# A change to a kernel

A Trainium2 kernel in raw Bass. Each change is traced through the code before it is run; then its result is given, and at the end why.

## The inputs

From the reference program:

~~~python
D_MODEL = 1024
BATCH = 1
SEQ = 256
DEPTH = 1
HEAD_DIM = 64
DIL_GROUPS = ((128, 1), (512, 4), (2048, 16))
DIL_HEADS = 4
DIL_WIDTH = len(DIL_GROUPS) * DIL_HEADS * HEAD_DIM
DIL_OUT = DIL_HEADS * HEAD_DIM
SWA_Q_HEADS = 16
SWA_KV_HEADS = 2
SWA_REP = SWA_Q_HEADS // SWA_KV_HEADS
SWA_WINDOW = 128
SWA_Q_WIDTH = SWA_Q_HEADS * HEAD_DIM
SWA_KV_WIDTH = SWA_KV_HEADS * HEAD_DIM
N_ALIBI_HEADS = SWA_Q_HEADS + len(DIL_GROUPS) * DIL_HEADS
ATTN_BLOCK = 128
SPLIT_SIZES = (DIL_WIDTH, DIL_WIDTH, DIL_WIDTH, SWA_Q_WIDTH, SWA_KV_WIDTH, SWA_KV_WIDTH, D_MODEL, D_MODEL)
SPLIT_POINTS = tuple(sum(SPLIT_SIZES[:i + 1]) for i in range(len(SPLIT_SIZES) - 1))
IN_COLS = sum(SPLIT_SIZES)
N_EXPERTS = 32
TOP_K = 4
D_FF = 1024
SWIGLU_LIMIT = 7.0
SWIGLU_ALPHA = 1.702
MOE_BLOCK = 128
LN_EPS = 1e-5
DEEPNORM_ALPHA = (2 * DEPTH) ** 0.25
DEEPNORM_BETA = (8 * DEPTH) ** -0.25
NEG_INF = -1e30
DEPTH_2 = 2
GRID_W = 64
CTX_LEN = 256
N_MIXERS = 2
CHUNK = 128
A_HEADS = 8
def setup_inputs(seed=0):
    out = dict(first_inputs(seed))
    for name, value in second_inputs(seed + 1).items():
        if name != "x":
            out[name + "_2"] = value
    return out
def setup_inputs(seed=0):
    import zlib
    import numpy as np
    out = dict(_drawn_inputs(seed))
    spreads = {}
    factors = {'sinks': 4.695,
     'b_gate': 6.561,
     'b_up': 8.0,
     'b_down': 4.538,
     'ctx_2': 4.363,
     'c_ctx_2': 5.753,
     'b_mod_2': 4.662,
     'a_norm_g_2': 27.799,
     'a_norm_b_2': 30.034,
     'a_b_s_2': 35.668,
     'b_w_gate_2': 4.322,
     'b_gate_bias_2': 8.0,
     'b_gn_g_2': 64.0}
    for name, (base, spread) in spreads.items():
        noise = np.random.default_rng([zlib.crc32(name.encode()), seed]).standard_normal(out[name].shape)
        drawn = base * np.exp(spread * noise) if base else spread * noise
        out[name] = __import__('jax').numpy.asarray(drawn.astype(out[name].dtype))
    for name, factor in factors.items():
        out[name] = (out[name] * factor).astype(out[name].dtype)
    return out
~~~

## The kernel

This version passes the check below. Parts that the changes do not touch are left out, as marked.

~~~python
from contextlib import ExitStack
import numpy as np
import concourse.bass as bass
from concourse import mybir
F32 = mybir.dt.float32
U32 = mybir.dt.uint32
I32 = mybir.dt.int32
ALU = mybir.AluOpType
ACT = mybir.ActivationFunctionType
AX = mybir.AxisListType
P = 128
D = 1024
KT = D // P
T = 256
TT = T // P
HD = 64
# ... lines 17 to 19 left out
SLOPES = [float(np.float32(2.0 ** (-8.0 * (h + 1) / N_SLOPES))) for h in range(N_SLOPES)]
# ... lines 21 to 25 left out
NE, TOPK, SLOTS = 32, 4, 64
# ... lines 27 to 30 left out
PH, PK, NKEY = 8, 16, 128
GH, DK, DV, RANK, TAU = 4, 128, 256, 16, 16.0
CH = 64
LOWEST = -3.0e38
SLOT = KT * 512
NSLOT = 6
class Marks:
    def __init__(self, nc, ctx):
        self.nc, self.ctx, self.sems, self.n, self.spare = nc, ctx, {}, {}, []
# ... lines 40 to 47 left out
            def _(sp):
                for name in names:
                    sp.sem_clear(self.sems[name])
# ... lines 51 to 53 left out
    def up(self, ins, name, by=1):
        ins.then_inc(self(name), by)
        self.n[name] = self.n.get(name, 0) + by
        return self.n[name]
class Chain:
    def __init__(self, marks, eng, name):
        self.marks, self.eng, self.name = marks, eng, name
    def __call__(self, ins, name=None):
        name = name or self.name
        value = self.marks.up(ins, name)
        self.eng.wait_ge(self.marks(name), value)
class Banks:
    def __init__(self, marks):
        self.marks, self.used = marks, [0] * 8
    def plan(self, names, banks):
        table = {}
        for i, name in enumerate(names):
            bank = banks[i % len(banks)]
            table[name] = (bank, self.used[bank])
            self.used[bank] += 1
        return table
    def wait_free(self, pe, where):
        bank, nth = where
        if nth:
            pe.wait_ge(self.marks(f"bank_free{bank}"), nth)
    def fill(self, ins, where):
        ins.then_inc(self.marks(f"bank_full{where[0]}"), 1)
    def wait_full(self, eng, where):
        eng.wait_ge(self.marks(f"bank_full{where[0]}"), where[1] + 1)
    def free(self, ins, where):
        ins.then_inc(self.marks(f"bank_free{where[0]}"), 1)
    def free_chained(self, eng, ins, where):
        ins.then_inc(self.marks(f"bank_free{where[0]}"), 1)
        eng.wait_ge(self.marks(f"bank_free{where[0]}"), where[1] + 1)
class Ring:
    def __init__(self, marks, mem, chunks):
        self.marks, self.mem, self.chunks, self.sent = marks, mem, chunks, 0
        self.at = {}
        for n, (name, _, _) in enumerate(chunks):
            self.at.setdefault(name, n)
    def load(self, sp, end):
        for n in range(self.sent, min(end, len(self.chunks))):
            slot, nth = n % NSLOT, n // NSLOT
            _, src, size = self.chunks[n]
            if nth:
                sp.wait_ge(self.marks(f"chunk_used{slot}"), nth)
            sp.dma_start(self.mem[:, slot, 0:size], src).then_inc(self.marks(f"chunk_in{slot}"), 16)
        self.sent = max(self.sent, min(end, len(self.chunks)))
    def upto(self, name, count):
        return self.at[name] + count + NSLOT
    def wait(self, pe, name, i=0):
        n = self.at[name] + i
        pe.wait_ge(self.marks(f"chunk_in{n % NSLOT}"), 16 * (n // NSLOT + 1))
        return self.mem[:, n % NSLOT, :].rearrange("p (k j) -> p k j", k=KT)
    def used(self, ins, name, i=0):
        ins.then_inc(self.marks(f"chunk_used{(self.at[name] + i) % NSLOT}"), 1)
def products(nc, out, pairs):
    for i, (lhs, rhs) in enumerate(pairs):
        last = nc.tensor.matmul(out, lhs, rhs, start=i == 0, stop=i == len(pairs) - 1)
    return last
class Memory:
    def __init__(self, nc, ctx):
        def sb(name, shape, dtype=F32):
            return ctx.enter_context(nc.sbuf_tensor("sb_" + name, shape, dtype))
        self.ring = sb("ring", [P, NSLOT, SLOT])
        self.arena = sb("arena", [P, 16384])
# ... lines 120 to 127 stand in the diff
        self.act = sb("act", [P, PK])
        self.stats = sb("stats", [P, 64])
        self.count = sb("count", [1, 2], I32)
        self.norms, self.rows_sent = 0, 0
        self.ps = ctx.enter_context(nc.psum_tensor("ps", [P, 8, 512], F32))
    def const(self, name):
        a, n = CONST_AT[name]
        return self.consts[:, a:a + n]
    def part(self, start, *dims):
        size = int(np.prod(dims))
        flat = self.arena[:, start:start + size]
        names = "abcd"[:len(dims)]
        if len(dims) == 1:
            return flat
        return flat.rearrange(f"p ({' '.join(names)}) -> p {' '.join(names)}",
                              **{n: d for n, d in zip(names, dims)})
def constants():
    j, i = np.arange(P)[:, None], np.arange(P)[None, :]
    same = (j // CH) == (i // CH)
    parts = {
# ... lines 148 to 165 left out
    for block, (at, nk) in enumerate(((0, 128), (128, 256))):
# ... lines 167 to 172 left out
def attention(nc, d, m, M, banks, ring):
# ... lines 174 to 181 left out
    sc = rows[:, 2048:2048 + 2 * 772].rearrange("p (u c) -> p u c", u=2)
    spare = m.X[:, 2:4, :].rearrange("p a b -> p (a b)")
    dist = spare[:, 0:1536].rearrange("p (k c) -> p k c", k=4)
    sinks = spare[:, 1536:1552]
    X = m.X
# ... lines 187 to 197 left out
    with nc.Block() as block:
        @block.sync
        def _(sp):
            sp.dma_start(xT, d["xT"]).then_inc(M("xT_in"), 16)
            ring.load(sp, 2)
            sp.dma_start(m.consts[:, :], d["consts"]).then_inc(M("consts_in"), 16)
            sp.dma_start(dist, d["dist"]).then_inc(M("dist_in"), 16)
            sp.dma_start(sinks, d["sinks"].to_broadcast([P, 16])).then_inc(M("dist_in"), 16)
            sp.dma_start(X[:, 0:TT, :], d["x"].rearrange("(t p) c -> p t c", p=P)).then_inc(M("x_in"), 16)
            ring.load(sp, ring.upto("w_out", 2))
        @block.tensor
        def _(pe):
# ... lines 210 to 252 left out
            def scores(u):
# ... lines 254 to 258 left out
                for g in range(blocks(units[u])[0]):
                    if kind == "dil":
                        rows_ = slice((h % 2) * HD, (h % 2) * HD + HD)
                        qt, kt = Q_A + 2 * g + h // 2, K_A + 2 * g + h // 2
                    else:
                        rows_ = slice(g * HD, (g + 1) * HD)
# ... lines 265 to 274 left out
            for u, unit in enumerate(units):
# ... lines 276 to 293 left out
                for g in range(n_seg):
                    for kb in range(nb):
                        i = g * nb + kb
                        if kind == "dil":
                            rows_ = slice((h % 2) * HD, (h % 2) * HD + HD)
                            col, start, stop = g * 256 + h * HD, i == 0, i == n_seg * nb - 1
                        else:
                            rows_ = slice(g * HD, (g + 1) * HD)
# ... lines 302 to 324 left out
            for i in range(4):
                half, t = i // 2, i % 2
# ... lines 327 to 386 left out
        def _(dve):
            step = Chain(M, dve, "dve_step")
            dve.wait_ge(M("dist_in"), 32)
            def biased(u):
# ... lines 391 to 398 left out
                for g in range(n_seg):
                    if kind == "dil":
                        kindd, slope, col, src = 1 + g, SLOPES[16 + 4 * g + h], g * nk, g * nk
# ... lines 402 to 447 left out
            for i in range(KT):
                where = gm["m", i]
                banks.wait_full(dve, where)
                ins = nc.vector.tensor_tensor(tmp, m.ps[:, where[0], :].rearrange("p (a b) -> p a b", a=2), both[:, :, i, :], ALU.mult)
# ... lines 452 to 466 left out
def norm_dve(nc, dve, step, m, M, x, n, out=None):
# ... lines 468 to 484 left out
    for i, src in enumerate(sources):
# ... lines 486 to 497 left out
        self.top = m.part(4704, TT, 8)
        self.top_i = m.part(4720, TT, 8)
        self.top_at = m.arena[:, 4736:4744].bitcast(U32)
        self.exp = m.part(4752, 8)
        self.gatesT = m.part(4800, T)
        self.total = m.part(5056, NE + 2)
# ... lines 504 to 516 left out
        self.select = m.part(3072, SLOTS)
def route(nc, d, m, M, banks, ring):
# ... lines 519 to 523 left out
    with nc.Block() as block:
        @block.sync
        def _(sp):
            load_rows(sp, M, m, [d["lns"][i:i + 1, :] for i in range(4)])
            for dst, src in ((x.router, d["router_w"]), (x.router_b[0:1, :], d["router_b"]), (x.b_gate[0:NE, :], d["b_gate"]),
                             (x.b_up[0:NE, :], d["b_up"]), (x.b_down[0:NE, :], d["b_down"])):
                sp.dma_start(dst, src).then_inc(M("router_in"), 16)
            ring.load(sp, ring.at["moe"] + NSLOT)
# ... lines 532 to 581 left out
        def _(dve):
# ... lines 583 to 590 left out
            for t in range(TT):
# ... lines 592 to 594 left out
                top = x.top[:, t, :]
# ... lines 596 to 615 left out
            for t in range(TT):
                where = small["place", t]
                banks.wait_full(dve, where)
                ins = nc.vector.tensor_tensor(x.place[:, t, 0:NE], m.ps[:, where[0], 0:NE], x.chosen[:, t, :], ALU.mult)
# ... lines 620 to 629 left out
def moe(nc, d, m, M, banks, ring):
# ... lines 631 to 639 left out
    more = range(1, PASSES)
    def name(base, p):
        return base if p == 0 else base + "_more"
    def at(p, e, base=0):
# ... lines 644 to 650 left out
    def overflow(eng, body):
        count = eng.value_load(m.count[0:1, 0:1], min_val=0, max_val=T)
# ... lines 653 to 655 left out
    with nc.Block() as block:
# ... lines 657 to 778 left out
        def _(dve):
            step = Chain(M, dve, "dve_step")
            iota = m.const("iota")
# ... lines 782 to 787 left out
            def select(p, e):
                nc.vector.tensor_copy(x.select[0:NE, :], m.const("ident")[0:NE, bass.ds(e, 1)].to_broadcast([NE, SLOTS]))\
                    .then_inc(M(name("select_ready", p)), 1)
# ... lines 791 to 795 left out
            def one_pass(p):
# ... lines 797 to 807 left out
                with dve.Fori(0, NE) as e:
# ... lines 809 to 817 left out
                    nc.vector.tensor_tensor(x.g, x.g, x.sig, ALU.mult).then_inc(M(name("gs_ready", p)), 1)
# ... lines 819 to 828 left out
            for t in range(TT):
                X = m.X[:, t, :]
# ... lines 831 to 835 left out
SHIFT1, SCALE1, GATE1, SHIFT2, SCALE2, GATE2 = range(6)
def modulations(nc, d, m, M, banks, ring):
    bias = m.part(0, 2, 6 * D)
    c = m.H[:, 0, 0:KT * 2].rearrange("p (k s) -> p k s", k=KT)
    sc = m.H[:, 0, 16:16 + KT * 2].rearrange("p (k s) -> p k s", k=KT)
    stage = m.H[0:2, 1:4, :].rearrange("p a (b c) -> p (a b) c", b=2)
    n_stage = 6
    groups = [(layer, n) for layer in range(2) for n in range(12)]
    plan = banks.plan(groups, [0, 1, 2, 3])
    with nc.Block() as block:
        @block.sync
        def _(sp):
            sp.dma_start(c, d["c"]).then_inc(M("c_in"), 16)
            sp.dma_start(bias[0:1, :, :], d["b_mod"].rearrange("(o l) n -> o l n", o=1)).then_inc(M("c_in"), 16)
            sp.dma_start(m.X[:, 2:4, :], d["ctx"].rearrange("(t p) c -> p t c", p=P)).then_inc(M("ctx_in"), 16)
            for layer in range(2):
                for n in range(12):
# ... lines 853 to 855 left out
                    sp.dma_start(d["mod"][layer, :, n * 512:(n + 1) * 512], stage[:, i % n_stage, :]).then_inc(M(f"mod_out{i % n_stage}"), 16)
            for i in range(n_stage):
                sp.wait_ge(M(f"mod_out{i}"), 16 * (len(groups) // n_stage))
            sp.wait_ge(M("ctx_in"), 16)
        @block.tensor
        def _(pe):
            pe.wait_ge(M("c_in"), 32)
            pe.wait_ge(M("silu_c"), 1)
            for layer, n in groups:
                w = ring.wait(pe, "w_mod0", 12 * layer + n)
                where = plan[layer, n]
                banks.wait_free(pe, where)
                pairs = [(m.const("ones")[0:1, 0:2], bias[0:1, layer, n * 512:(n + 1) * 512])]
                pairs += [(sc[:, k, :], w[:, k, :]) for k in range(KT)]
# ... lines 870 to 879 stand in the diff
            nc.scalar.activation(sc, c, ACT.Silu).then_inc(M("silu_c"), 1)
            for i, (layer, n) in enumerate(groups):
                where = plan[layer, n]
                banks.wait_full(act, where)
                if i >= n_stage:
                    act.wait_ge(M(f"mod_out{i % n_stage}"), 16 * (i // n_stage))
                ins = nc.scalar.activation(stage[:, i % n_stage, :], m.ps[0:2, where[0], :], ACT.Copy,
                                           bias=1.0 if n // 2 in (SCALE1, SCALE2) else 0.0)
                banks.free_chained(act, ins, where)
                act.sem_inc(M("mod_staged"), 1)
def mod_row(d, layer, stream, which):
    return d["mod"][layer, stream:stream + 1, which * D:(which + 1) * D]
def modulate(nc, d, m, M, banks, ring, layer, scale, shift, tiles):
    hT = m.part(0, KT, tiles * P)
    plan = banks.plan([(t, n) for t in range(tiles) for n in range(2)], list(range(8)))
    base = M.n.get("h_ready_now", 0)
    with nc.Block() as block:
# ... lines 897 to 902 stand in the diff
            dve.wait_ge(M("rows_in"), m.rows_sent)
            for t in range(tiles):
                step(nc.vector.tensor_tensor(m.H[:, t, :], m.X[:, t, :], row(m, 2 * (t // 2)), ALU.mult))
                step(nc.vector.tensor_tensor(m.H[:, t, :], m.H[:, t, :], row(m, 2 * (t // 2) + 1), ALU.add), "h_ready_now")
        @block.tensor
        def _(pe):
            for t in range(tiles):
                pe.wait_ge(M("h_ready_now"), base + t + 1)
                for n in range(2):
                    where = plan[t, n]
                    banks.wait_free(pe, where)
                    for k in range(4):
                        last = nc.tensor.transpose(m.ps[:, where[0], k * P:(k + 1) * P],
                                                   m.H[:, t, (4 * n + k) * P:(4 * n + k + 1) * P], m.const("ident"))
                    banks.fill(last, where)
        @block.scalar
        def _(act):
            for t in range(tiles):
                for n in range(2):
                    where = plan[t, n]
                    banks.wait_full(act, where)
                    ins = nc.scalar.activation(hT[:, 4 * n:4 * n + 4, t * P:(t + 1) * P],
                                               m.ps[:, where[0], :].rearrange("p (k c) -> p k c", k=4), ACT.Copy)
                    banks.free(ins, where)
def residual(nc, d, m, M, banks, sums, layer, gate, which, tiles, out=None):
# ... lines 928 to 931 left out
    with nc.Block() as block:
        @block.sync
        def _(sp):
            load_rows(sp, M, m, [mod_row(d, layer, 0, gate), mod_row(d, layer, tiles // 2 - 1, gate),
                                 d["ln_g"][2 * layer + which:2 * layer + which + 1, :], d["ln_b"][2 * layer + which:2 * layer + which + 1, :]])
            if out is not None:
                view = out.rearrange("a (t p) c -> p (a t) c", p=P)
                for t in range(tiles):
                    sp.wait_ge(M("x_done"), base + t + 1)
                    sp.dma_start(view[:, t, :], m.X[:, t, :]).then_inc(M("stored"), 16)
                sp.wait_ge(M("stored"), 16 * tiles)
        @block.scalar
        def _(act):
            for t in range(tiles):
                norm_act(nc, act, m, M, n0 + t + 1)
        @block.vector
        def _(dve):
            step = Chain(M, dve, "dve_step")
            dve.wait_ge(M("rows_in"), m.rows_sent)
            for t in range(tiles):
                X = m.X[:, t, :]
                for n in range(2):
                    where = sums[t, n]
                    banks.wait_full(dve, where)
                    half = slice(n * 512, (n + 1) * 512)
                    ins = nc.vector.tensor_tensor(tmp[:, half], m.ps[:, where[0], :], row(m, t // 2)[:, half], ALU.mult)
# ... lines 958 to 962 left out
def chunk_mlp(nc, d, m, M, banks, ring):
    tiles = 4
# ... lines 965 to 972 left out
    z = banks.plan([(n, t) for n in range(4) for t in range(tiles)], list(range(8)))
    mixed = banks.plan([(t, n) for t in range(tiles) for n in range(2)], list(range(8)))
    turned = banks.plan([(t, n) for t in range(tiles) for n in range(2)], list(range(8)))
    sums = banks.plan([(t, n) for t in range(tiles) for n in range(2)], list(range(8)))
    with nc.Block() as block:
        @block.sync
        def _(sp):
# ... lines 980 to 986 stand in the diff
                w = ring.wait(pe, "a_w_in", n)
                for t in range(tiles):
                    where = z[n, t]
                    banks.wait_free(pe, where)
                    last = products(nc, m.ps[:, where[0], :], [(hT[:, k, t * P:(t + 1) * P], w[:, k, :]) for k in range(KT)])
                    banks.fill(last, where)
                pe.wait_ge(M(f"bank_full{where[0]}"), where[1] + 1)
                pe.sem_inc(M(f"chunk_used{(ring.at['a_w_in'] + n) % NSLOT}"), 1)
            pe.wait_ge(M("mlp_in"), 32)
            for t in range(tiles):
                pe.wait_ge(M("v_normed"), t + 1)
                for n in range(2):
                    where = mixed[t, n]
                    banks.wait_free(pe, where)
                    for k in range(4):
                        head = 4 * n + k
# ... lines 1003 to 1015 left out
            for n in range(2):
                w = ring.wait(pe, "a_w_out", n)
# ... lines 1018 to 1023 left out
                pe.sem_inc(M(f"chunk_used{(ring.at['a_w_out'] + n) % NSLOT}"), 1)
        @block.scalar
        def _(act):
            def gelu(n, t):
# ... lines 1028 to 1031 left out
                act.sem_inc(M("z_ready"), 1)
# ... lines 1033 to 1040 left out
            for t in range(tiles):
                for n in range(2):
# ... lines 1043 to 1047 left out
                    act.sem_inc(M("gatedT_ready"), 1)
        @block.vector
        def _(dve):
# ... lines 1051 to 1053 left out
            for t in range(tiles):
# ... lines 1055 to 1058 left out
                step(nc.vector.tensor_tensor(V, V, row(m, 1), ALU.add), "v_normed")
            for t in range(tiles):
                dve.wait_ge(M("z_ready"), 3 * tiles + t + 1)
                for n in range(2):
                    where = mixed[t, n]
                    banks.wait_full(dve, where)
                    half = slice(n * 512, (n + 1) * 512)
                    bias = b_s[:, 4 * n:4 * n + 4].rearrange("p (h c) -> p h c", c=1).to_broadcast([P, 4, P])
                    ins = nc.vector.tensor_tensor(tmp[:, half].rearrange("p (h c) -> p h c", h=4),
                                                  m.ps[:, where[0], :].rearrange("p (h c) -> p h c", h=4), bias, ALU.add)
# ... lines 1069 to 1101 stand in the diff
                if h % 4 == 0:
                    w = ring.wait(pe, f"w_q{layer}", h // 4)
                where = q["q", h]
                banks.wait_free(pe, where)
                j = h % 4
                last = products(nc, m.ps[:, where[0], 0:tok], [(w[:, k, j * P:(j + 1) * P], hT[:, k, :]) for k in range(KT)])
                banks.fill(last, where)
# ... lines 1109 to 1126 stand in the diff
                where = q["q", h]
                banks.wait_full(act, where)
# ... lines 1129 to 1192 stand in the diff
    v_buf = [m.part((BUFS + b) * D, D) for b in range(BUFS)]
    cur = [m.cur_idx[:, 0:PK], m.cur_idx[:, PK:2 * PK]]
    sums = banks.plan([(t, n) for t in range(tiles) for n in range(2)], list(range(2 * tiles)))
    pairs = PH // 2
    slots = PH * PK
    with nc.Block() as block:
        @block.gpsimd
        def _(pool):
            for t in range(tiles):
                with pool.Fori(0, pairs) as i:
                    for hh in range(2):
                        done = i * 2 * PK + ((first + t) * slots + hh * PK)
                        pool.wait_ge(M("idx_ready"), i * 2 + ((first + t) * PH + layer + hh + 1))
                        for lot in range(PK // LOT):
                            for table, bufs, free, arrived in ((d[f"u{layer}"], u_buf, "u_free", "u_in"),
                                                               (d[f"v{layer}"], v_buf, "v_free", "v_in")):
                                for j in range(LOT):
                                    k = lot * LOT + j
                                    b = k % BUFS
                                    pool.wait_ge(M(free), done + k + 1)
                                    pool.sem_inc(M("gather_ticket"), 1)
                                    pool.indirect_dma_start(bufs[b], None, table, bass.IndirectOffsetOnAxis(cur[hh][:, k:k + 1], 0))\
                                        .then_inc(M(f"{arrived}{b}"), 16)
        @block.vector
        def _(dve):
            def arrivals(t, i, hh, k):
# ... lines 1219 to 1228 stand in the diff
                            dve.wait_ge(M(f"u_in{b}"), arrivals(t, i, hh, k))
                            nc.vector.scalar_tensor_tensor(out=u_buf[b], in0=u_buf[b], scalar=1.0, in1=m.H[:, t, :], op0=ALU.mult,
                                                           op1=ALU.mult, accum_out=m.dots[:, k:k + 1]).then_inc(M("u_free"), 1)
                            if k % LOT == LOT - 1:
# ... lines 1233 to 1249 stand in the diff
                                act.wait_ge(M("u_free"), i * 2 * PK + (n + LOT + BUFS))
                                a = slice(k, k + LOT)
                                nc.scalar.activation(m.act[:, a], m.dots[:, a], ACT.Gelu_apprx_tanh).then_inc(M("gelu_done"), 1)
                                act.wait_ge(M("act_ready"), i * (2 * PK // LOT) + (n // LOT + 1))
                            act.wait_ge(M("v_free"), i * 2 * PK + (n - 3 + BUFS))
                            nc.scalar.activation(m.diag[k % 4], m.const("ident"), ACT.Copy, scale=m.act[:, k:k + 1]).then_inc(M("diag_ready"), 1)
        @block.tensor
        def _(pe):
            if first == 0:
                pe.sem_inc(M("v_free"), BUFS)
            for t in range(tiles):
                out = [m.ps[:, sums[t, n][0], :] for n in range(2)]
                for n in range(2):
                    banks.wait_free(pe, sums[t, n])
                    nc.tensor.matmul(out[n], m.const("zero"), m.H[:, t, 0:512], start=True, stop=False, skip_group_check=True)
                with pe.Fori(0, pairs) as i:
                    for hh in range(2):
                        for k in range(PK):
                            n_ = (first + t) * slots + hh * PK + k
                            b = k % BUFS
                            pe.wait_ge(M("diag_ready"), i * 2 * PK + (n_ + 1))
                            pe.wait_ge(M(f"v_in{b}"), i * (16 * 2 * PK // BUFS) + 16 * (n_ // BUFS + 1))
# ... lines 1272 to 1279 left out
def gla(nc, d, m, M, banks, ring):
    tiles = 4
# ... lines 1282 to 1289 left out
    H = m.H[:, :, :].rearrange("p a b -> p (a b)")
    qT = H[:, 0:1024].rearrange("p (h t) -> p h t", h=GH)
# ... lines 1292 to 1325 left out
    sums = banks.plan([(t, n) for t in range(TT) for n in range(2)], [0, 1, 2, 3])
    with nc.Block() as block:
        @block.sync
        def _(sp):
            sp.dma_start(w_gl, d["b_w_gl"]).then_inc(M("gla_in"), 16)
            sp.dma_start(w_gate[0:RANK + 1, :, :], d["b_w_gate"]).then_inc(M("gla_in"), 16)
            sp.dma_start(gn, d["b_gn_g"].to_broadcast([P, D])).then_inc(M("gla_in"), 16)
            ring.load(sp, ring.at["b_w_out"] + 2 + NSLOT)
        @block.tensor
        def _(pe):
# ... lines 1336 to 1355 left out
                    pe.sem_inc(M(f"chunk_used{(ring.at['b_w_in'] + chunk) % NSLOT}"), 1)
# ... lines 1357 to 1380 left out
                    banks.fill(nc.tensor.matmul(m.ps[:, where[0], :], m.const(("after", "before")[j]), g[:, t, j, :], start=True, stop=True), where)
# ... lines 1382 to 1390 left out
            def scores(h):
                where = atts["att", h]
                banks.wait_free(pe, where)
                for j in range(2):
                    for t in range(TT):
                        cols = slice(t * P, (t + 1) * P)
                        last = nc.tensor.matmul(m.ps[:, where[0], (j * TT + t) * P:(j * TT + t + 1) * P], k_in[:, j, h, cols],
                                                q_in[:, j, h, cols], start=True, stop=True)
                banks.fill(last, where)
# ... lines 1400 to 1402 left out
            for h in range(GH):
# ... lines 1404 to 1413 left out
                for s in range(8):
                    for j in range(2):
                        t, c = steps[j][s]
                        rows_ = slice(c * CH, (c + 1) * CH)
# ... lines 1418 to 1451 left out
        def _(act):
# ... lines 1453 to 1458 left out
            for job in jobs:
# ... lines 1460 to 1462 left out
                src = m.ps[:, where[0], :]
                func, scale = ACT.Copy, 1.0
# ... lines 1465 to 1470 left out
                else:
                    dst = (kT if kind == "kT" else qT)[:, 2 * i:2 * i + 2, :].rearrange("p a b -> p (a b)")
                    scale = 1.0 if kind == "kT" else DK ** -0.5
# ... lines 1474 to 1520 left out
        def _(dve):
# ... lines 1522 to 1524 left out
            for n, (t, j) in enumerate([(t, j) for t in range(tiles) for j in range(2)]):
# ... lines 1526 to 1530 left out
                ins = nc.vector.scalar_tensor_tensor(out=a, in0=z, scalar=-1.0, in1=low, op0=ALU.mult, op1=ALU.max)
# ... lines 1532 to 1545 left out
            def masked(h):
# ... lines 1547 to 1552 left out
                for j in range(2):
                    part = a[:, j * T:(j + 1) * T].rearrange("p (t i) -> p t i", t=TT)
                    mask = m.const(("fwd", "bwd")[j]).rearrange("p (o i) -> p o i", o=1).to_broadcast([P, TT, P])
                    ins = nc.vector.tensor_tensor(part, part, mask, ALU.mult)
# ... lines 1557 to 1561 left out
            for h in range(GH):
                if h + 1 < GH:
                    masked(h + 1)
                for s in range(7):
                    for j in range(2):
# ... lines 1567 to 1576 left out
                        else:
                            col = (j * GH + h) * 8 + 2 * t + c
                            ins = nc.vector.scalar_tensor_tensor(out=new, in0=S[:, j, (s - 1) % 2, :], scalar=decay[:, col:col + 1], in1=kv_,
                                                                 op0=ALU.mult, op1=ALU.add)
                        banks.free_chained(dve, ins, there)
                        dve.sem_inc(M(f"state_ready{j}"), 1)
# ... lines 1583 to 1594 left out
def program(nc, d, out):
    with ExitStack() as ctx:
        m = Memory(nc, ctx)
        d = dict(d, mod=nc.dram_tensor("mod_rows", [2, 2, 6 * D], F32, kind="Internal").ap())
        M = Marks(nc, ctx)
        banks = Banks(M)
# ... lines 1601 to 1605 left out
        for layer in range(2):
# ... lines 1607 to 1612 left out
        chunks += [("w_q1", d["w_q"][1, n], SLOT) for n in range(2)]
        ring = Ring(M, m.ring, chunks)
        attention(nc, d, m, M, banks, ring)
        route(nc,d,m,M,banks,ring)
        moe(nc,d,m,M,banks,ring)
        M.retire(LASTING)
        modulations(nc, d, m, M, banks, ring)
        modulate(nc, d, m, M, banks, ring, 0, SCALE1, SHIFT1, 4)
# ... lines 1621 to 1634 stand in the diff
    lead = w.shape[:-2]
    n = w.shape[-1] // 512
    w = w.reshape(*lead, KT, P, n, 512)
    k = len(lead)
    return np.ascontiguousarray(w.transpose(*range(k), k + 2, k + 1, k, k + 3)).reshape(*lead, n, P, KT * 512)
def pair_heads(w, axis):
    w = np.moveaxis(w, axis, -1)
    w = w.reshape(*w.shape[:-1], 2, SWA_PAIRS, HD).swapaxes(-3, -2).reshape(*w.shape[:-1], -1)
    return np.moveaxis(w, -1, axis)
# ... lines 1644 to 1702 left out
~~~

## The check

Each version is built for the chip and then run in the instruction-level simulator with its race detector on. The run must end, and the outputs must be finite and agree with the reference within bounds. A version can fail by a data race, a semaphore race, a deadlock, NaN or inf, wrong values, a read of memory that it has not written, or a refusal by the build. The simulator fills memory that was never written with NaN and refuses most reads of bytes that still belong to an earlier tile.

## Change 1, to the kernel above

~~~diff
--- before.py
+++ after.py
@@ -120,8 +120,8 @@
         self.H = sb("H", [P, 4, D])
         self.X = sb("X", [P, 4, D])
         self.consts = sb("consts", [P, CONST_COLS])
-        self.idx = sb("idx", [P, 4 * P + PK], U32)
-        self.wts = sb("wts", [P, 4 * P])
+        self.idx = sb("idx", [P, 2 * PK], U32)[:, :]
+        self.wts = sb("wts", [P, 4 * PK])
         self.diag = [sb(f"diag{i}", [P, P])[:, :] for i in range(4)]
         self.cur_idx = sb("cur_idx", [P, 2 * PK], U32)
         self.dots = sb("dots", [P, PK])
@@ -870,10 +870,6 @@
                 banks.fill(products(nc, m.ps[0:2, where[0], :], pairs), where)
                 pe.wait_ge(M(f"bank_full{where[0]}"), where[1] + 1)
                 pe.sem_inc(M(f"chunk_used{(ring.at['w_mod0'] + 12 * layer + n) % NSLOT}"), 1)
-        @block.vector
-        def _(dve):
-            nc.vector.memset(m.idx[:, :], 0).then_inc(M("idx_clear"), 1)
-            dve.wait_ge(M("idx_clear"), 1)
         @block.scalar
         def _(act):
             act.wait_ge(M("c_in"), 32)
@@ -897,6 +893,8 @@
         @block.sync
         def _(sp):
             load_rows(sp, M, m, [mod_row(d, layer, s, w) for s in range(tiles // 2) for w in (scale, shift)])
+            if (layer, scale) == (1, SCALE1):
+                ring.load(sp, ring.at["b_w_in"] + NSLOT)
         @block.vector
         def _(dve):
             step = Chain(M, dve, "dve_step")
@@ -980,7 +978,7 @@
             sp.dma_start(w_s, d["a_w_s"]).then_inc(M("mlp_in"), 16)
             sp.dma_start(b_s, d["a_b_s"]).then_inc(M("mlp_in"), 16)
             load_rows(sp, M, m, [d["a_norm"][i:i + 1, :] for i in range(2)])
-            ring.load(sp, ring.at["a_w_out"] + 2 + NSLOT)
+            ring.load(sp, ring.at["w_q0"] + 2 + NSLOT - FREE_SLOTS)
         @block.tensor
         def _(pe):
             for n in range(4):
@@ -1069,33 +1067,25 @@
                     banks.free_chained(dve, ins, where)
                 step(nc.vector.tensor_tensor(u[:, t, :], u[:, t, :], tmp, ALU.mult), "gated_ready")
     return sums
-def select(nc, d, m, M, banks, ring, layer, tiles):
+PAIRS = PH // 2
+SCORES = 4 * NKEY
+FREE_SLOTS = 3
+def pair_scores(m):
+    return m.ring[:, NSLOT - FREE_SLOTS:, :].rearrange("p a b -> p (a b)")
+def scores(nc, d, m, M, banks, ring, layer, tiles):
     tok = tiles * P
     hT = m.part(0, KT, tok)
     qT = m.part(4096, PH, tok)
-    s = m.part(8192, 16, NKEY)
-    rest = m.part(10240, 16, NKEY)
-    keys = m.part(12288, NKEY)
-    best = m.part(12416, 2, PH, PK)
-    best_at = m.arena[:, 12672:12928].bitcast(U32).rearrange("p (r k) -> p r k", r=16)
-    best_i = m.part(12928, 2, PH, PK)
-    sums = m.part(0, PH, PK, PK)
-    sums_rest = m.part(2048, PH, PK * PK)
-    top = m.part(13184, PH, PK)
-    top_at = m.arena[:, 13312:13440].bitcast(U32).rearrange("p (h k) -> p h k", h=PH)
-    part_at = m.arena[:, 13440:13568].bitcast(U32)
-    parts = m.part(13568, 2, P)
-    found = m.part(13824, 2, P)
-    hit = m.part(10240, P, PK)
-    z = m.part(14080, 2 * PH)
+    keys = m.part(8192, NKEY)
+    out = pair_scores(m)
     q = banks.plan([("q", h) for h in range(PH)], [0, 1, 2, 3])
-    sc = banks.plan([(t, p, i) for t in range(tiles) for p in range(2) for i in range(2)], [4, 5, 6, 7])
+    sc = banks.plan([(t, i) for t in range(tiles) for i in range(PAIRS)], [4, 5, 6, 7])
     L = f"_{layer}"
     with nc.Block() as block:
         @block.sync
         def _(sp):
             sp.dma_start(keys, d["keys"][layer]).then_inc(M("keys_in"), 16)
-            ring.load(sp, ring.at[f"w_q{layer}"] + 2 + NSLOT)
+            ring.load(sp, ring.at[f"w_q{layer}"] + 2 + NSLOT - FREE_SLOTS)
         @block.tensor
         def _(pe):
             for h in range(PH):
@@ -1109,18 +1099,20 @@
                 if j == 3:
                     pe.wait_ge(M(f"bank_full{where[0]}"), where[1] + 1)
                     pe.sem_inc(M(f"chunk_used{(ring.at[f'w_q{layer}'] + h // 4) % NSLOT}"), 1)
-            pe.wait_ge(M("qT_ready" + L), PH)
             pe.wait_ge(M("keys_in"), 16 * (layer + 1))
             for t in range(tiles):
-                for p in range(2):
-                    for i in range(2):
-                        where = sc[t, p, i]
-                        banks.wait_free(pe, where)
+                for i in range(PAIRS):
+                    if t == 0:
+                        pe.wait_ge(M("qT_ready" + L), 2 * i + 2)
+                    where = sc[t, i]
+                    banks.wait_free(pe, where)
+                    for p in range(2):
                         rows_ = slice(p * HD, (p + 1) * HD)
-                        for k in range(4):
-                            last = nc.tensor.matmul(m.ps[:, where[0], k * P:(k + 1) * P], qT[rows_, 4 * i + k, t * P:(t + 1) * P],
+                        for hh in range(2):
+                            c = (2 * p + hh) * NKEY
+                            last = nc.tensor.matmul(m.ps[:, where[0], c:c + NKEY], qT[rows_, 2 * i + hh, t * P:(t + 1) * P],
                                                     keys[rows_, :], start=True, stop=True)
-                        banks.fill(last, where)
+                    banks.fill(last, where)
         @block.scalar
         def _(act):
             for h in range(PH):
@@ -1129,64 +1121,109 @@
                 banks.free_chained(act, nc.scalar.activation(qT[:, h, :], m.ps[:, where[0], 0:tok], ACT.Copy), where)
                 act.sem_inc(M("qT_ready" + L), 1)
             for t in range(tiles):
-                if t:
-                    act.wait_ge(M("scores_sorted" + L), t)
-                for p in range(2):
-                    for i in range(2):
-                        where = sc[t, p, i]
-                        banks.wait_full(act, where)
-                        r = 8 * p + 4 * i
-                        ins = nc.scalar.activation(s[:, r:r + 4, :].rearrange("p a b -> p (a b)"), m.ps[:, where[0], :], ACT.Copy)
-                        banks.free_chained(act, ins, where)
-                        act.sem_inc(M("scores_out" + L), 1)
-                act.wait_ge(M("peer_top" + L), t + 1)
-                nc.scalar.activation(top, top, ACT.Exp).then_inc(M("peer_exp" + L), 1)
+                for i in range(PAIRS):
+                    where = sc[t, i]
+                    banks.wait_full(act, where)
+                    at = (t * PAIRS + i) * SCORES
+                    banks.free(nc.scalar.activation(out[:, at:at + SCORES], m.ps[:, where[0], :], ACT.Copy), where)
         @block.vector
         def _(dve):
-            step = Chain(M, dve, "dve_step")
-            def each(make, rows_):
-                for r in range(rows_):
-                    value = M.up(make(r), "dve_step")
-                dve.wait_ge(M("dve_step"), value)
-            def top16(src, spare, values, places, rows_):
-                each(lambda r: nc.vector.max(values[:, r, 0:8], src[:, r, :]), rows_)
-                each(lambda r: nc.vector.max_index(places[:, r, 0:8], values[:, r, 0:8], src[:, r, :]), rows_)
-                each(lambda r: nc.vector.match_replace(out=spare[:, r, :], in_to_replace=values[:, r, 0:8], in_values=src[:, r, :],
-                                                       imm_value=LOWEST), rows_)
-                each(lambda r: nc.vector.max(values[:, r, 8:16], spare[:, r, :]), rows_)
-                each(lambda r: nc.vector.max_index(places[:, r, 8:16], values[:, r, 8:16], spare[:, r, :]), rows_)
-            iota = m.const("iota")[:, 0:PK].rearrange("p (o j) -> p o j", o=1)
-            best16 = best.rearrange("p a h k -> p (a h) k")
-            for t in range(tiles):
-                dve.wait_ge(M("scores_out" + L), 4 * (t + 1))
-                top16(s, rest, best16, best_at, 16)
-                dve.sem_inc(M("scores_sorted" + L), 1)
-                step(nc.vector.tensor_copy(best_i.rearrange("p a h k -> p (a h) k"), best_at))
-                first = best[:, 0, :, :].rearrange("p h (k o) -> p h k o", o=1).to_broadcast([P, PH, PK, PK])
-                second = best[:, 1, :, :].rearrange("p h (o k) -> p h o k", o=1).to_broadcast([P, PH, PK, PK])
-                step(nc.vector.tensor_tensor(sums, first, second, ALU.add))
-                top16(sums.rearrange("p h a b -> p h (a b)"), sums_rest, top, top_at, PH)
-                flat = top_at.rearrange("p h k -> p (h k)")
-                for n, (op, by) in enumerate(((ALU.logical_shift_right, 4), (ALU.bitwise_and, 15))):
-                    step(nc.vector.tensor_scalar(part_at, flat, by, None, op))
-                    step(nc.vector.tensor_copy(parts[:, n, :], part_at))
-                for n in range(2):
-                    at = parts[:, n, :].rearrange("p (r o) -> p r o", o=1).to_broadcast([P, P, PK])
-                    step(nc.vector.tensor_tensor(hit, at, iota.to_broadcast([P, P, PK]), ALU.is_equal))
-                    keys_i = best_i[:, n, :, :].rearrange("p h (o k) -> p h o k", o=1).to_broadcast([P, PH, PK, PK])
-                    hit4 = hit.rearrange("p (h k) j -> p h k j", h=PH)
-                    step(nc.vector.tensor_tensor(hit4, hit4, keys_i, ALU.mult))
-                    step(nc.vector.tensor_reduce(found[:, n, :], hit, axis=AX.X, op=ALU.add))
-                step(nc.vector.scalar_tensor_tensor(out=m.idx[:, t * P:(t + 1) * P], in0=found[:, 0, :], scalar=float(NKEY),
-                                                    in1=found[:, 1, :], op0=ALU.mult, op1=ALU.add))
-                step(nc.vector.tensor_copy(z[:, 0:PH], top[:, :, 0]))
-                z3 = z.rearrange("p (a h o) -> p a h o", a=2, o=1)
-                step(nc.vector.tensor_tensor(top, top, z3[:, 0, :, :].to_broadcast([P, PH, PK]), ALU.subtract), "peer_top" + L)
-                dve.wait_ge(M("peer_exp" + L), t + 1)
-                step(nc.vector.tensor_reduce(z[:, 0:PH], top, axis=AX.X, op=ALU.add))
-                step(nc.vector.reciprocal(z[:, PH:2 * PH], z[:, 0:PH]))
-                step(nc.vector.tensor_tensor(m.wts[:, t * P:(t + 1) * P].rearrange("p (h k) -> p h k", h=PH), top,
-                                             z3[:, 1, :, :].to_broadcast([P, PH, PK]), ALU.mult))
+            at = tiles * PAIRS * SCORES
+            dve.wait_ge(M("qT_ready" + L), PH)
+            nc.vector.memset(out[:, at:at + SCORES], 0.0).then_inc(M("list_ended"), 1)
+            dve.wait_ge(M("list_ended"), layer + 1)
+class Search:
+    def __init__(self, nc, dve, m, M, total):
+        self.nc, self.dve, self.m, self.M, self.n, self.total = nc, dve, m, M, 0, total
+        at = (4 * PAIRS + 1) * SCORES
+        def part(size):
+            nonlocal at
+            at += size
+            return pair_scores(m)[:, at - size:at]
+        self.s = part(SCORES).rearrange("p (r k) -> p r k", r=4)
+        self.rest = part(SCORES).rearrange("p (r k) -> p r k", r=4)
+        self.best = part(4 * PK).rearrange("p (r k) -> p r k", r=4)
+        self.best_at = part(4 * PK).bitcast(U32).rearrange("p (r k) -> p r k", r=4)
+        self.best_i = part(4 * PK).rearrange("p (r k) -> p r k", r=4)
+        self.sums = part(2 * PK * PK)
+        self.sums_rest = part(2 * PK * PK).rearrange("p (h k) -> p h k", h=2)
+        self.top = part(2 * PK).rearrange("p (h k) -> p h k", h=2)
+        self.top_at = part(2 * PK).bitcast(U32).rearrange("p (h k) -> p h k", h=2)
+        self.part_at = part(2 * PK).bitcast(U32)
+        self.parts = part(4 * PK).rearrange("p (n k) -> p n k", n=2)
+        self.found = part(4 * PK).rearrange("p (n k) -> p n k", n=2)
+        self.hit = part(2 * PK * PK)
+        self.z = part(4)
+    def each(self, instructions):
+        for ins in instructions:
+            ins.then_inc(self.M("search_step"), 1)
+            self.n += 1
+        self.dve.wait_ge(self.M("search_step"), self.total(self.n))
+    def stage(self, n, scores_at, exp_count):
+        v = self.nc.vector
+        s, rest, best, best_at, top, top_at = self.s, self.rest, self.best, self.best_at, self.top, self.top_at
+        sums = self.sums.rearrange("p (h k) -> p h k", h=2)
+        if n == 0:
+            self.each([v.tensor_copy(s.rearrange("p r k -> p (r k)"), pair_scores(self.m)[:, scores_at])])
+        elif n == 1:
+            self.each([v.max(best[:, r, 0:8], s[:, r, :]) for r in range(4)])
+        elif n == 2:
+            self.each([v.max_index(best_at[:, r, 0:8], best[:, r, 0:8], s[:, r, :]) for r in range(4)])
+        elif n == 3:
+            self.each([v.match_replace(out=rest[:, r, :], in_to_replace=best[:, r, 0:8], in_values=s[:, r, :], imm_value=LOWEST)
+                       for r in range(4)])
+        elif n == 4:
+            self.each([v.max(best[:, r, 8:16], rest[:, r, :]) for r in range(4)])
+        elif n == 5:
+            self.each([v.max_index(best_at[:, r, 8:16], best[:, r, 8:16], rest[:, r, :]) for r in range(4)])
+        elif n == 6:
+            four = best.rearrange("p (a h) k -> p a h k", a=2)
+            first = four[:, 0, :, :].rearrange("p h (k o) -> p h k o", o=1).to_broadcast([P, 2, PK, PK])
+            second = four[:, 1, :, :].rearrange("p h (o k) -> p h o k", o=1).to_broadcast([P, 2, PK, PK])
+            self.each([v.tensor_copy(self.best_i, best_at),
+                       v.tensor_tensor(self.sums.rearrange("p (h a b) -> p h a b", h=2, a=PK), first, second, ALU.add)])
+        elif n == 7:
+            self.each([v.max(top[:, h, 0:8], sums[:, h, :]) for h in range(2)])
+        elif n == 8:
+            self.each([v.max_index(top_at[:, h, 0:8], top[:, h, 0:8], sums[:, h, :]) for h in range(2)])
+        elif n == 9:
+            self.each([v.match_replace(out=self.sums_rest[:, h, :], in_to_replace=top[:, h, 0:8], in_values=sums[:, h, :],
+                                       imm_value=LOWEST) for h in range(2)])
+        elif n == 10:
+            self.each([v.max(top[:, h, 8:16], self.sums_rest[:, h, :]) for h in range(2)])
+        elif n == 11:
+            self.each([v.max_index(top_at[:, h, 8:16], top[:, h, 8:16], self.sums_rest[:, h, :]) for h in range(2)])
+        elif n in (12, 13):
+            op, by = ((ALU.logical_shift_right, 4), (ALU.bitwise_and, 15))[n - 12]
+            self.each([v.tensor_scalar(self.part_at, top_at.rearrange("p h k -> p (h k)"), by, None, op)])
+            self.each([v.tensor_copy(self.parts[:, n - 12, :], self.part_at)])
+        elif n in (14, 15):
+            half, rows_ = n - 14, 2 * PK
+            at = self.parts[:, half, :].rearrange("p (r o) -> p r o", o=1).to_broadcast([P, rows_, PK])
+            hit = self.hit.rearrange("p (r j) -> p r j", j=PK)
+            iota = self.m.const("iota")[:, 0:PK].rearrange("p (o j) -> p o j", o=1)
+            self.each([v.tensor_tensor(hit, at, iota.to_broadcast([P, rows_, PK]), ALU.is_equal)])
+            keys_i = self.best_i[:, 2 * half:2 * half + 2, :].rearrange("p h (o k) -> p h o k", o=1).to_broadcast([P, 2, PK, PK])
+            hit4 = self.hit.rearrange("p (h k j) -> p h k j", h=2, j=PK)
+            self.each([v.tensor_tensor(hit4, hit4, keys_i, ALU.mult)])
+            self.each([v.tensor_reduce(self.found[:, half, :], hit, axis=AX.X, op=ALU.add)])
+        elif n == 16:
+            z3 = self.z.rearrange("p (a h o) -> p a h o", a=2, o=1)
+            self.each([v.tensor_copy(self.z[:, 0:2], top[:, :, 0])])
+            v.tensor_tensor(top, top, z3[:, 0, :, :].to_broadcast([P, 2, PK]), ALU.subtract).then_inc(self.M("peer_top"), 1)
+        elif n == 17:
+            self.dve.wait_ge(self.M("peer_exp"), exp_count)
+            self.each([v.tensor_reduce(self.z[:, 0:2], top, axis=AX.X, op=ALU.add)])
+            self.each([v.reciprocal(self.z[:, 2:4], self.z[:, 0:2])])
+        elif n == 18:
+            z3 = self.z.rearrange("p (a h o) -> p a h o", a=2, o=1)
+            self.each([v.tensor_tensor(self.m.wts[:, 2 * PK:4 * PK].rearrange("p (h k) -> p h k", h=2), top,
+                                       z3[:, 1, :, :].to_broadcast([P, 2, PK]), ALU.mult)])
+        elif n == 19:
+            self.each([v.scalar_tensor_tensor(out=self.m.idx, in0=self.found[:, 0, :], scalar=float(NKEY), in1=self.found[:, 1, :],
+                                              op0=ALU.mult, op1=ALU.add)])
+SEARCH_END = 19
+SEARCH_STEPS = 1 + 4 * 5 + 2 + 2 * 5 + 4 + 6 + 1 + 2 + 1 + 1
 BUFS, LOT = 8, 4
 def peer(nc, d, m, M, banks, layer, tiles, first):
     u_buf = [m.part(b * D, D) for b in range(BUFS)]
@@ -1219,10 +1256,19 @@
                 return 16 * (((first + t) * slots + hh * PK + k) // BUFS + 1) + i * (16 * 2 * PK // BUFS)
             if first == 0:
                 dve.sem_inc(M("u_free"), BUFS)
-            for t in range(tiles):
-                if t == 0:
-                    nc.vector.tensor_copy(cur[0], m.idx[:, t * P:t * P + PK]).then_inc(M("idx_ready"), 1)
+            searched = first * PAIRS + layer
+            head = Search(nc, dve, m, M, lambda n: searched * SEARCH_STEPS + n)
+            for n in range(SEARCH_END + 1):
+                head.stage(n, slice(0, SCORES), searched + 1)
+            nc.vector.tensor_copy(m.wts[:, 0:2 * PK], m.wts[:, 2 * PK:4 * PK]).then_inc(M("wts_moved"), 1)
+            nc.vector.tensor_copy(cur[0], m.idx[:, 0:PK]).then_inc(M("idx_ready"), 1)
+            dve.wait_ge(M("wts_moved"), searched + 1)
+            for t in range(tiles):
                 with dve.Fori(0, pairs) as i:
+                    done = searched + t * PAIRS + 1
+                    following = Search(nc, dve, m, M, lambda n: i * SEARCH_STEPS + (done * SEARCH_STEPS + n))
+                    def stage(n):
+                        following.stage(n, bass.ds(i * SCORES + (t * PAIRS + 1) * SCORES, SCORES), i + (done + 1))
                     for hh in range(2):
                         for k in range(PK):
                             b = k % BUFS
@@ -1233,17 +1279,31 @@
                                 lots = ((first + t) * slots + hh * PK + k) // LOT + i * (2 * PK // LOT)
                                 dve.wait_ge(M("gelu_done"), lots + 1)
                                 a = m.act[:, k + 1 - LOT:k + 1]
-                                nc.vector.tensor_tensor(a, a, m.wts[:, bass.ds(i * 2 * PK + (t * P + hh * PK + k + 1 - LOT), LOT)], ALU.mult)\
+                                nc.vector.tensor_tensor(a, a, m.wts[:, hh * PK + k + 1 - LOT:hh * PK + k + 1], ALU.mult)\
                                     .then_inc(M("act_ready"), 1)
+                            if hh == 0:
+                                stage(k)
+                            elif k < LOT:
+                                stage(PK + k)
                             if k == LOT - 1:
                                 dve.wait_ge(M("v_free"), i * 2 * PK + ((first + t) * slots + hh * PK + BUFS))
-                                nc.vector.tensor_copy(cur[1 - hh], m.idx[:, bass.ds(i * 2 * PK + (t * P + (hh + 1) * PK), PK)])\
-                                    .then_inc(M("idx_ready"), 1)
+                                nc.vector.tensor_copy(cur[1 - hh], m.idx[:, (1 - hh) * PK:(2 - hh) * PK]).then_inc(M("idx_ready"), 1)
+                    dve.wait_ge(M("act_ready"), i * (2 * PK // LOT) + ((first + t + 1) * slots // LOT - (pairs - 1) * 2 * PK // LOT))
+                    nc.vector.tensor_copy(m.wts[:, 0:2 * PK], m.wts[:, 2 * PK:4 * PK]).then_inc(M("wts_moved"), 1)
+                    dve.wait_ge(M("wts_moved"), i + (done + 1))
         @block.scalar
         def _(act):
+            searched = first * PAIRS + layer
+            top = Search(nc, None, m, M, None).top
+            def search_exp(count):
+                act.wait_ge(M("peer_top"), count)
+                nc.scalar.activation(top, top, ACT.Exp).then_inc(M("peer_exp"), 1)
+            search_exp(searched + 1)
             for t in range(tiles):
                 with act.Fori(0, pairs) as i:
                     for hh in range(2):
+                        if hh == 1:
+                            search_exp(i + (searched + t * PAIRS + 2))
                         for k in range(PK):
                             n = (first + t) * slots + hh * PK + k
                             if k % LOT == 0:
@@ -1621,14 +1681,14 @@
         sums = chunk_mlp(nc, d, m, M, banks, ring)
         residual(nc, d, m, M, banks, sums, 0, GATE1, 0, 4)
         modulate(nc, d, m, M, banks, ring, 0, SCALE2, SHIFT2, 4)
-        select(nc, d, m, M, banks, ring, 0, 4)
+        scores(nc, d, m, M, banks, ring, 0, 4)
         sums = peer(nc, d, m, M, banks, 0, 4, 0)
         residual(nc, d, m, M, banks, sums, 0, GATE2, 1, 4)
         modulate(nc, d, m, M, banks, ring, 1, SCALE1, SHIFT1, 4)
         sums = gla(nc, d, m, M, banks, ring)
         residual(nc, d, m, M, banks, sums, 1, GATE1, 0, 2)
         modulate(nc, d, m, M, banks, ring, 1, SCALE2, SHIFT2, 2)
-        select(nc, d, m, M, banks, ring, 1, 2)
+        scores(nc, d, m, M, banks, ring, 1, 2)
         sums = peer(nc, d, m, M, banks, 1, 2, 4)
         residual(nc, d, m, M, banks, sums, 1, GATE2, 1, 2, out)
 def chunked(w):
~~~

### Trace

1. Hunks in order.
   - Memory: `m.idx` becomes a [P, 32] view and `m.wts` becomes [P, 64].
   - `modulations`: the `m.idx` memset and its `idx_clear` wait go.
   - `modulate`: for layer 1 with SCALE1, a ring load up to `b_w_in + 6`.
   - `chunk_mlp`: the load bound becomes `w_q0 + 5`.
   - `scores` replaces `select`: raw pair scores go from banks 4-7 to ring slots 3-5, then 512 zeros, under `list_ended`.
   - `Search`: twenty stages in the same slots, under `search_step`, `peer_top`, `peer_exp`.
   - `peer`: the search of the following pair is woven into the gather loop, with `wts_moved`. The scalar engine gains `search_exp`.
   - `program`: the calls are renamed.

2. Space in the borrowed slots. Three slots of 4096 floats give 12288. Scores take 4*4*512 = 8192, zeros reach 8704, and `Search` starts at `(4 * PAIRS + 1) * SCORES` = 8704. Its parts are 512+512+64+64+64+512+512+32+32+32+64+64+512+4 = 2980, ending at 11684. It fits. For layer 1 the zeros sit at 4096 to 4608, below the search area.

3. Does a ring DMA land in slots 3-5 while scores live there? Let a = `ring.at["w_q0"]`. The load in `chunk_mlp` stops before a+5, and the load in `scores` has the same bound, so it adds nothing for layer 0. Chunks a+2 to a+4 are prefetched. They fall in slots 0-2 exactly when a % 6 is 4. The 24 modulation, 4 `a_w_in` and 2 `a_w_out` chunks are printed, but the chunks of attention and the experts are listed in omitted lines, so the residue cannot be formed. Nothing printed contradicts it, and the choice of the top three slots is consistent with residue 4. For layer 1, `w_q1` is last in the list, so nothing is loaded after it.

4. Are the weights in those slots finished with before they are overwritten? With residue 4, `w_q0` sits in slots 4 and 5. The scalar engine copies scores only after its loop over all eight heads, each with `banks.wait_full(act, where)`, so every q product has completed. The memset waits `M("qT_ready" + L), PH`, which follows the same waits. Both closed.

5. Reload after the peer. The new `ring.load(sp, ring.at["b_w_in"] + NSLOT)` runs in a later block than `peer`. Chunk a+5 waits for the use of a-1 (`a_w_out`), and a+6 and a+7 wait for `w_q0`; all were counted in earlier blocks. No wait depends on `gla`, so there is no cycle.

6. PSUM in `scores`. One bank now receives p = 0 and p = 1: `c = (2 * p + hh) * NKEY` gives columns 0, 128, 256, 384, one full bank of 512. The operands are `qT[rows_, ...]` with rows 0-63 and then 64-127, that is, two row tiles writing one bank with only queue order between them. The old code gave each p its own bank. The Trainium skill's PSUM page says different row tiles may not access one bank at the same time, and that two TensorE writes from different row tiles of one tiling mode into one bank and quadrant raise a collision. This is a real hazard on silicon. Whether the simulator's detector treats two instructions of one in-order queue as conflicting is not shown. Numerically each output has `start=True, stop=True` on disjoint columns, so nothing accumulates and values are right. This stays open as a risk.

7. Bank counts: 16 fills on four banks for layer 0, each freed once by `banks.free`. PE waits `2 * i + 2` on `qT_ready` for t = 0, and pair 3 waits for 8, which covers later tiles.

8. Step totals of the search: 1 + 20 + 2 + 10 + 4 + 6 + 1 + 2 + 1 + 1 = 48, which matches the `each` calls (stage 16 counts one; its subtract goes to `peer_top`). Layer 0 runs 1 + 16 = 17 searches, and layer 1 starts at `first * PAIRS + layer` = 17. In tile 0, trip 0, the wait is 48 + n; in tile 3, trip 3, `done` = 13, so it is 16*48 + n. Consistent.

9. Score offsets: the head uses pair 0, and trip i of tile t reads `(t * PAIRS + 1 + i) * 512`. The last trip of tile 3 reads at 8192, the zero list, written under `list_ended`. All-zero input gives finite results that no gather uses. Row order r = 2p + hh agrees with `four[:, 0]` and `best_i[:, 2 * half:...]`, and `found` is (head, k) like `idx`.

10. Index hand-over. At hh = 0, k = 3, `cur[1]` takes `idx[16:32]` of the current pair. Stage 19 overwrites `idx` at hh = 1, k = 3, just before `cur[0]` takes `idx[0:16]`. Is the earlier read of `idx` ordered with that write? The copy raises `idx_ready`, the pool waits for it before the hh = 1 gathers, and the vector engine waits `u_in` of those gathers before stage 19. Closed. The first `cur[0]` copy is ordered the same way through the hh = 0 gathers.
    Counts: 33 per layer 0, and layer 1's first wait is 32 + 1 + 1 = 34.

11. Weights. Multiplies read `wts[0:32]` and stage 18 writes 32-63. At the trip's end the wait is 8i + 32(first+t+1) - 24, which for trip 0 of tile 0 is 8: all eight lots multiplied. The move then reaches `wts_moved` = `i + (done + 1)`; 2 on the first trip, after the head's 1. Stage 18 of the next trip follows that wait.

12. Exponential handshake: stage 16 at hh = 1, k = 0 raises `peer_top`, and the scalar engine waits i + searched + 4t + 2. Stage 17 at k = 1 waits `i + (done + 1)`, the same number. Nothing touches `top` between. Can it lock? Before `search_exp` the scalar engine needs only `act_ready` of lot 3 of hh = 0, already given at k = 15, and `v_free` for diagonals, which needs items up to 11 consumed by PE. The hh = 1 u gathers at k = 0, 1 need u items 8 and 9 of hh = 0 used and earlier v buffers freed. None needs stage 17. No cycle.

13. Removed waits: `idx_clear` guarded a read past the end of the index list. Now `m.idx` is written by the head's stage 19 before any copy, and `wts[0:32]` by the head's move. `scores_sorted` guarded reuse of one score buffer; each tile now has its own.

14. Weighing. Counts, hand-overs and space close. The riskiest new access is the scalar write of scores into slots 3 and 4; the per-head `banks.wait_full` closes it against the weight reads. Two points remain: the two row tiles in one PSUM bank, if the check models that conflict, and the unseen residue of the ring. Neither is a certain failure from the printed lines, so a pass is forecast, with a PSUM conflict as the first alternative.

Verdict before the run: it passes the check (chance of passing: 68 in 100).

### Result

The version failed with a data race.

~~~text
PsumBankConflict: PSUM bank conflict (core 0): PE WRITE(ps) and the earlier PE WRITE(ps) both use PSUM bank 4, partitions 0-31, and nothing orders them: the earlier instruction is PE instruction #3831 and engine PE is only synchronized with PE instructions through #3829. PSUM collision: two Tensor Engine matmuls from different row tiles (stationary operands at SBUF partitions 0 and 64, tiling mode 64x128) write the same PSUM bank quadrant (partitions 0-127 and 0-127) without ordering. The PE array runs different row tiles of one tiling mode concurrently; on trn2 this is NRT error 1004 (PSUM_COLLISION) at 4 or more fp32 columns per matmul and silently wrong sums at 1-2 columns.
Prior Instruction I-4916 :  PE Matmult out=[dt.float32@ps_set+2176:[[4096, 128], [1, 128]]] in=[dt.float32@sb_arena_set+8192:[[16384, 64], [1, 128]], dt.float32@sb_arena_set+4608:[[16384, 64], [1, 128]]] start_tensor_calc=True stop_tensor_calc=True tile_size=(64, 128) tile_position=(0, 0) 
Current Instruction I-4917 :  PE Matmult out=[dt.float32@ps_set+2304:[[4096, 128], [1, 128]]] in=[dt.float32@sb_arena_set+1056768:[[16384, 64], [1, 128]], dt.float32@sb_arena_set+1052672:[[16384, 64], [1, 128]]] start_tensor_calc=True stop_tensor_calc=True tile_size=(64, 128) tile_position=(64, 0) 
~~~

## Trying a fix

Step 6 found it: PE's write at `tile_position=(64, 0)` follows the one at `(0, 0)` into bank 4, and PE is synchronized only through #3829, before #3831. Each bank needs one `p`; regrouping four heads per bank supplies that without another semaphore.

~~~diff
--- before.py
+++ after.py
@@ -1080,5 +1080,5 @@
     out = pair_scores(m)
     q = banks.plan([("q", h) for h in range(PH)], [0, 1, 2, 3])
-    sc = banks.plan([(t, i) for t in range(tiles) for i in range(PAIRS)], [4, 5, 6, 7])
+    sc = banks.plan([(t, i, p) for t in range(tiles) for i in range(2) for p in range(2)], [4, 5, 6, 7])
     L = f"_{layer}"
     with nc.Block() as block:
@@ -1102,16 +1102,15 @@
             pe.wait_ge(M("keys_in"), 16 * (layer + 1))
             for t in range(tiles):
-                for i in range(PAIRS):
+                for i in range(2):
                     if t == 0:
-                        pe.wait_ge(M("qT_ready" + L), 2 * i + 2)
-                    where = sc[t, i]
-                    banks.wait_free(pe, where)
+                        pe.wait_ge(M("qT_ready" + L), 4 * i + 4)
                     for p in range(2):
+                        where = sc[t, i, p]
+                        banks.wait_free(pe, where)
                         rows_ = slice(p * HD, (p + 1) * HD)
-                        for hh in range(2):
-                            c = (2 * p + hh) * NKEY
-                            last = nc.tensor.matmul(m.ps[:, where[0], c:c + NKEY], qT[rows_, 2 * i + hh, t * P:(t + 1) * P],
+                        for k in range(4):
+                            last = nc.tensor.matmul(m.ps[:, where[0], k * NKEY:(k + 1) * NKEY], qT[rows_, 4 * i + k, t * P:(t + 1) * P],
                                                     keys[rows_, :], start=True, stop=True)
-                    banks.fill(last, where)
+                        banks.fill(last, where)
         @block.scalar
         def _(act):
@@ -1122,9 +1121,13 @@
                 act.sem_inc(M("qT_ready" + L), 1)
             for t in range(tiles):
-                for i in range(PAIRS):
-                    where = sc[t, i]
-                    banks.wait_full(act, where)
-                    at = (t * PAIRS + i) * SCORES
-                    banks.free(nc.scalar.activation(out[:, at:at + SCORES], m.ps[:, where[0], :], ACT.Copy), where)
+                for i in range(2):
+                    for p in range(2):
+                        where = sc[t, i, p]
+                        banks.wait_full(act, where)
+                        at = (t * PAIRS + 2 * i) * SCORES
+                        two = out[:, at:at + 2 * SCORES].rearrange("p (g c) -> p g c", g=2)
+                        ins = nc.scalar.activation(two[:, :, 2 * p * NKEY:2 * (p + 1) * NKEY],
+                                                   m.ps[:, where[0], :].rearrange("p (g c) -> p g c", g=2), ACT.Copy)
+                        banks.free(ins, where)
         @block.vector
         def _(dve):
~~~

Every bank now takes four matmuls of one row tile, and its next fill waits for the scalar copy. Fills per bank stay at one per tile. The strided copy sends bank columns 0-255 and 256-511 to two successive pairs, at offset `2 * p * NKEY`, so the search finds its old layout. The woven search has not run yet, and the ring residue rests on left-out lines; its counts recount correctly, so a pass is likely. Chance of passing: 82 in 100.

The patched version passed the check.

The pass confirms that giving each bank fill one row tile cures the fault, with the woven search and its counts in the same run; no hunk was tested alone, the ring residue stays unseen, and the patched version was not run on a chip. "Each bank needs one `p`" is too strong: a wait between the two would also serve. Given up: the first scores wait for four heads of `qT`, not two.

## Why change 1 failed

The deciding rule is in the Trainium skill's PSUM page: different row tiles may not write one bank and quadrant at once, and software must order them. Before the change `where = sc[t, p, i]` stood inside both loops, so each bank fill held one `p`, and reuse of a bank passed `banks.wait_free`.

The fault is real on a chip too: the page measured error 1004 at four or more fp32 columns per matmul, and each of these writes `NKEY`, 128.

The trace in hindsight. Step 6 went wrong at its close. It had the row tiles and the rule, then left the point as "a risk" because the detector's treatment of one in-order queue was unknown. Step 14 carried that into a pass: its "Neither is a certain failure" is false for the row tiles, and the riskiest new access was this pair of PSUM writes, not the scalar write it named.

The assumption was that queue order might satisfy the check. The PSUM page says the opposite for this case: the row-tile rule is about two TensorE writes, which always share that queue, and software must ensure the order. The printed loop has no wait between p = 0 and p = 1, so the two writes were certain to be issued unordered.

Step 6 also lets "values are right" stand beside a collision that on a chip reports an error. Steps 2 and 8 recount correctly: the parts sum to 2980 and end at 11684, and the steps total 48. The patched version leaves both as they are.

To carry over. When a change packs matmuls into one PSUM bank, compare the start partitions of their SBUF operands: writes from different row tiles of one tiling mode to the same bank and quadrant need a wait or an explicit drain between them, or separate banks, even on one queue and with disjoint columns.
